# A change to a kernel

A Trainium2 kernel in raw Bass. Each change is traced through the code before it is run; then its result is given, and at the end why.

## The inputs

From the reference program:

~~~python
D_MODEL = 1024
BATCH = 1
SEQ = 512
DEPTH = 2
DEC_BATCH = 8
DEC_SEQ = 4
PAST_LEN = 1024
PAGE_SIZE = 128
N_BRANCH = 4
D_BR = D_MODEL // N_BRANCH
HEAD_DIM = 64
N_HEADS = D_BR // HEAD_DIM
CONV_W = 3
POOL_WINDOWS = (2, 4, 8, 16)
POOL_GROUP = D_BR // len(POOL_WINDOWS)
POOL_CTX = max(POOL_WINDOWS) - 1
RANK_W = D_MODEL // 16
RANK_A = D_MODEL // 16
RANK_G = D_MODEL // 8
D_CONV_IN = 3 * D_BR
D_RWKV_IN = 3 * D_BR + RANK_W + RANK_A + RANK_G
D_POOL_IN = D_BR
D_SB_IN = 3 * D_BR
D_IN = D_CONV_IN + D_RWKV_IN + D_POOL_IN + D_SB_IN
IN_SPLITS = (D_CONV_IN, D_CONV_IN + D_RWKV_IN, D_CONV_IN + D_RWKV_IN + D_POOL_IN)
RWKV_SPLITS = (D_BR, 2 * D_BR, 3 * D_BR, 3 * D_BR + RANK_W, 3 * D_BR + RANK_W + RANK_A)
D_FF = ((8 * D_MODEL // 3 + 127) // 128) * 128
N_MOD = 9
SB_BLOCK = 128
SB_BIAS_INIT = -8.0
EPS = 1e-6
LNX_EPS = 64e-5
kernel_name = 'hybrid_conv_rwkv7_pool_stickbreak_step'
~~~

The reference program's inputs, by name, type and shape:

~~~text
x_prompt: float32 [1, 512, 1024]
x_sample: float32 [8, 4, 1024]
c_prompt: float32 [1, 1024]
c_sample: float32 [8, 1024]
cache_k: float32 [2, 80, 128, 4, 64]
cache_v: float32 [2, 80, 128, 4, 64]
page_table: int32 [8, 8]
state_conv: float32 [2, 8, 2, 256]
state_shift: float32 [2, 8, 1024]
state_wkv: float32 [2, 8, 4, 64, 64]
state_pool: float32 [2, 8, 15, 256]
ada_w: float32 [2, 1024, 9216]
ada_b: float32 [2, 9216]
norm_g: float32 [2, 3, 1024]
w_ffn_up: float32 [2, 2, 1024, 5632]
w_ffn_down: float32 [2, 2, 2816, 1024]
w_in: float32 [2, 1024, 2816]
conv_w: float32 [2, 3, 256]
rwkv_mu: float32 [2, 1024]
rwkv_w0: float32 [2, 256]
rwkv_w2: float32 [2, 64, 256]
rwkv_a0: float32 [2, 256]
rwkv_a2: float32 [2, 64, 256]
rwkv_g2: float32 [2, 128, 256]
rwkv_k_k: float32 [2, 256]
rwkv_k_a: float32 [2, 256]
rwkv_r_k: float32 [2, 256]
rwkv_lnx_g: float32 [2, 256]
rwkv_lnx_b: float32 [2, 256]
pool_w: float32 [2, 4, 64, 64]
pool_scale: float32 [2, 256]
q_norm_g: float32 [2, 64]
k_norm_g: float32 [2, 64]
sb_bias: float32 [2, 4]
w_gate: float32 [2, 4, 1024, 1024]
w_branch: float32 [2, 4, 256, 1024]
w_out: float32 [2, 1024, 1024]
~~~

## The kernel

This version passes the check below. Parts that the changes do not touch are left out, as marked.

~~~python
from contextlib import ExitStack
import numpy as np
import concourse.bass as bass
from concourse import mybir
F32 = mybir.dt.float32
I32 = mybir.dt.int32
ALU = mybir.AluOpType
ACT = mybir.ActivationFunctionType
P = 128
D_MODEL, DEPTH = 1024, 2
KT = D_MODEL // P
TP, NSEQ, TD = 512, 8, 4
# ... lines 13 to 15 left out
NTT = TP // P
# ... lines 17 to 35 left out
(BLK, TRI, CAUS, CNEG) = [MASKS + P * i for i in range(4)]
# ... lines 37 to 44 left out
NCST = SEQM + NSEQ
def constants():
# ... lines 47 to 50 left out
    for at, m in ((IDENT, i == j), (ONES, i >= 0), (BLK, same(HD)), (TRI, i >= j), (CAUS, i < j)):
# ... lines 52 to 56 left out
    c[:, CNEG:CNEG + P] = np.where(i < j, 0.0, NEG)
# ... lines 58 to 63 left out
    earlier = (seq[:, None] == k // TD) & (k % TD < q[:, None])
# ... lines 65 to 75 left out
ADAB, NG, MU, CW, W0, A0, KK_, KA, RK, LG, LB, PSC, QN, KN, SBB = (
# ... lines 77 to 89 left out
        return {"M1": (1, 2), "M2": (3, 10), "M6": (4, 9), "M7": (5, 11), "M5": (6, 12), "M4": (7, 13),
                "M3": (8, 14)}[name][q]
    return 7 * q + ("M1", "M6", "M2", "M7", "M5", "M4", "M3").index(name) + 1
SEG = {0: (0, 0, 512), 1: (1, 0, 384), 2: (2, 0, 256), 3: (1, 384, 128)}
OFF = {kt: 512 * b + c for kt, (b, c, _) in SEG.items()}
BRANCH_ORDER = (2, 0, 3, 1)
BRANCH_ROWS = (4, 0, 6)
FILLS = 48
ADA_FIRST, ADA_UP = 8, 28
CHUNK = 4
assert ADA_FIRST + ADA_UP == 9 * CHUNK
ADA_AT = [[] for _ in range(FT)]
for _i in range(ADA_UP):
    ADA_AT[3 * (_i // CHUNK) + (min(_i % CHUNK, 2) if _i < 6 * CHUNK else _i % CHUNK)].append(_i)
UP_PLACE = [q + sum(len(a) for a in ADA_AT[0:q]) for q in range(FT)]
ADA_PLACE = {i: UP_PLACE[q] + 1 + j for q in range(FT) for j, i in enumerate(ADA_AT[q])}
CHUNK_DONE = {q: a[-1] // CHUNK + 2 for q, a in enumerate(ADA_AT) if a[-1] % CHUNK == CHUNK - 1}
DOWN_CHUNKS = ((0, 4), (4, 4), (8, 3))
DOWN = 4 * len(DOWN_CHUNKS)
SEVEN = ("down0", "out", "down1")
SEVEN_CHUNKS = (DOWN_CHUNKS, ((0, 4),), DOWN_CHUNKS)
IN_UNITS = 4 + 7 * 10
STAGES = [("ada", ADA_FIRST, ADA_FIRST), ("up0", FT + ADA_UP, FT + ADA_UP),
          ("down0", DOWN, DOWN), ("in", 11, IN_UNITS), ("gate", 24, 2 * FILLS), ("gate_b", 8, 8),
          ("out", 4, 4), ("up1", FT, FT), ("down1", DOWN, DOWN)]
UNIT0, UNITS = {}, 0
for _n, _k in (("up0", FT), ("down0", DOWN), ("gate_b", 4), ("out", 4), ("up1", FT), ("down1", DOWN)):
    UNIT0[_n] = UNITS
    UNITS += _k
PART0, _at = {}, 0
for _n, _, _k in STAGES:
    PART0[_n] = _at
    _at += _k
PARTS = _at
LOAD0, LOADS = {}, 0
for _n, _k, _ in STAGES:
    LOAD0[_n] = LOADS
    LOADS += _k
TURNS_AT = {("in", 4): (0,), ("in", 8): (1, 2), ("in", 9): (3,), ("in", 10): (4,), ("gate", 0): (5,),
            ("gate", 1): (6,), ("gate", 2): (7,)}
def load_number(l, stage, i):
    return l * LOADS + LOAD0[stage] + i
def up_place(f, q):
    return UP_PLACE[q] if f == 0 else q
def unit_of(stage, i):
    return UNIT0[stage] + i
def in_half(n):
    j, c, hf = n // 4, n // 2 % 2, n % 2
    return (j, c, hf) if j else (j, hf, c)
# ... lines 139 to 146 stand in the diff
    if stage == "ada":
        k = n + 1
    elif stage == "in":
        k = 4 + 7 * n
    elif stage == "gate":
        k = n // 2 * 8 + 7 + n % 2
# ... lines 153 to 159 stand in the diff
    def upto(self, layer, n):
        return layer * (self.per_layer * self.unit) + (n * self.unit + self.credit)
def build(nc, xT, cT, cst_d, lp_d, pages_d, w_ada, w_up, w_down, w_in, w_gate, w_branch, w_out,
          cache_d, o_y, o_k, o_v, o_conv, o_shift, o_wkv, o_pool):
    ctx = ExitStack()
    with ctx:
        def sb(name, shape, dt=F32):
            return ctx.enter_context(nc.sbuf_tensor(name, shape, dt))
        def signal(name, per_layer, credit=0, unit=1):
            return Signal(ctx.enter_context(nc.semaphore(name)), per_layer, credit, unit)
        x = sb("x", [P, KT, T])
        u = sb("u", [P, KT, T])
        proj = sb("proj", [P, NIN, T])
        y = sb("y", [P, KT, T])
        ring = sb("ring", [P, R, PANEL])
        masked_room = sb("masked_room", [P, 16 * P])
        cst = sb("cst", [P, NCST])
        lp = sb("lp", [P, NLP])
        mod = sb("mod", [P, 72, 9])
        mod_a = sb("mod_a", [P, 24, 9])
        csil = sb("csil", [P, KT, 32])
        stage_out = sb("stage_out", [P, 2 * 18 + 8 * 9 + 2 * 9 * CTX])
        pages = sb("pages", [1, NSEQ * NPAGE], I32)
        ws = sb("ws", [P, 10760])
        hid, merged = proj, proj
        so_conv = stage_out[:, 0:36].rearrange("p (f n) -> p f n", f=2)
        so_shift = stage_out[:, 36:108].rearrange("p (f n) -> p f n", f=8)
        so_pool = stage_out[:, 108:378].rearrange("p (f n) -> p f n", f=2)
        def halves_of(v):
            return v.rearrange("p (a n) -> p a n", a=2)
        def carve(at, *shape):
            n = int(np.prod(shape))
            v = ws[:, at:at + n]
            if len(shape) == 2:
                v = v.rearrange("p (a b) -> p a b", a=shape[0])
            if len(shape) == 3:
                v = v.rearrange("p (a b c) -> p a b c", a=shape[0], b=shape[1])
            if len(shape) == 4:
                v = v.rearrange("p (a b c d) -> p a b c d", a=shape[0], b=shape[1], c=shape[2])
            return v, at + n
        CR = 4 * 1024
        cache, at = carve(0, 4, 4, 256)
        sq, at1 = carve(at, 2, T)
        rs, at1 = carve(at1, T)
        gt, at1 = carve(at1, 2, T)
        ptmp, at1 = carve(at1, T)
        wsum1, at1 = carve(at1, 4, 4, P)
        early, at1 = carve(at1, 4, HALF)
        assert at1 <= 10760, at1
# ... lines 209 to 219 left out
        NZ = 1280
# ... lines 221 to 226 left out
        zb, at1 = carve(at1, NZ)
        sp, at1 = carve(at1, NZ)
        sa, at1 = carve(at1, NZ)
# ... lines 230 to 233 left out
        own4, own2, own1 = sa[:, 0:512], sa[:, 512:768], sa[:, 768:896]
# ... lines 235 to 287 left out
        ps = ctx.enter_context(nc.psum_tensor("ps", [P, 8, 512], F32))
        x_room = nc.dram_tensor("x_room", (P, KT, T), F32).ap()
        in_tsum = x[:, :, :].rearrange("p a (b n) -> p (a b) n", n=HALF).rearrange("p (s k) n -> p s k n", s=4)
        def in_wsum(panel):
            tiles = {7: proj[:, 12:14, :], 8: proj[:, 14:16, :], 9: proj[:, 18:20, :], 10: proj[:, 20:22, :]}
            room = tiles[panel] if panel in tiles else y[:, 2 * (1 - panel % 2):2 * (1 - panel % 2) + 2, :]
# ... lines 294 to 317 left out
        def settled(bank=None):
            if bank is None:
                nc.vector.memset(pause_col(), 0.0)
            else:
                nc.tensor.matmul(ps[:, bank, 0:1], cst[:, ONES:ONES + P], cst[:, 0:1], start=True, stop=True)
        def col(at, n=1):
            return lp[:, at:at + n]
# ... lines 325 to 328 left out
        def across(v, n):
            return v.unsqueeze(1).to_broadcast([v.shape[0], n, v.shape[1]])
# ... lines 331 to 397 left out
        at_dve = signal("att_vector", 4 * 3)
# ... lines 399 to 407 left out
        rw_pe = signal("rwkv_tile_products", NTT * RW_PE)
        rw_dve = signal("rwkv_tile_vector", NTT * RW_DVE)
        rw_act = signal("rwkv_tile_scalar", NTT * RW_ACT)
# ... lines 411 to 416 left out
        vec = signal("vector_chain", VEC_LINKS)
        act_own = signal("scalar_chain", ACT_LINKS)
# ... lines 419 to 426 left out
        def _(sp_):
# ... lines 428 to 431 left out
            def source(stage, l, i, s):
# ... lines 433 to 443 left out
                if stage.startswith("gate"):
                    first = 12 if stage == "gate_b" else 0
                    return (w_branch if i % 2 else w_gate)[l * 16 + (first + i // 2)]
# ... lines 447 to 457 left out
            for l in range(DEPTH):
                sp_.wait_ge(mix_done.sem, mix_done.upto(l, 0))
                sp_.wait_ge(wkv_stored.sem, wkv_stored.upto(l, 0))
                for stage, n, _ in STAGES:
                    for i in range(n):
# ... lines 463 to 466 left out
                        if stage == "ada" and i == 2:
                            if l == 0:
                                sp_.dma_start(cst[:, 0:MASKS], cst_d[:, 0:MASKS]).then_inc(const_loaded.sem, 16)
                            sp_.dma_start(lp[:, 0:NVEC], lp_d[l][:, 0:NVEC]).then_inc(lp_loaded.sem, 16)
                        if stage == "up0" and i == 3:
                            if l == 0:
                                sp_.dma_start(cst[:, MASKS:NCST], cst_d[:, MASKS:NCST]).then_inc(mask_loaded.sem, 16)
# ... lines 474 to 486 left out
            sp_.wait_ge(y_stored.sem, 16)
            sp_.wait_ge(stored.sem, stored.upto(DEPTH, 0))
            sp_.wait_ge(kv_stored.sem, kv_stored.upto(DEPTH, 0))
            sp_.wait_ge(wkv_stored.sem, wkv_stored.upto(DEPTH, 0))
        @block.gpsimd
        def _(pool):
            pool.dma_start(pages[:, :], pages_d).then_inc(pages_loaded.sem, 16)
            pool.wait_ge(pages_loaded.sem, 16)
            for l in range(DEPTH):
                def cache_loads(first, last):
                    for n0 in range(first, last, 4):
                        numbers = [[page_number(pool, n, pg) for pg in range(4)] for n in (n0, n0 + 1)]
                        for n in (n0, n0 + 1):
                            pool.wait_ge(cache_used.sem, cache_used.upto(l, n - 3))
                            for pg in range(4):
                                pool.dma_start(cache[:, n % 4, pg, :], page(l, n, numbers[n % 4][pg]))\
                                    .then_inc(cache_loaded[n % 4].sem, 16)
                def block_sums(stage, place, unit, n):
                    slot, sums = panel_wait(pool, l, stage, place), wsum[unit % 2][:, :, 0:n]
                    w = ring[:, slot, 0:512 * n].rearrange("p (k m) -> p k m", k=2 * n)
                    a11, a12, a21, a22 = w[:, 0:n, 0:P], w[:, n:2 * n, 0:P], w[:, 0:n, P:256], w[:, n:2 * n, P:256]
                    if l or unit >= 2:
                        free = 7 * (unit - 2) + 7
                        if unit - 2 in (UNIT0["up0"], UNIT0["up1"]):
                            free = 7 * (unit - 2) + up_product(0, "M3")
                        pool.wait_ge(wi_pe.sem, wi_pe.upto(l, free))
                    nc.gpsimd.tensor_tensor(sums[:, 0], a21, a22, ALU.add).then_inc(w_sums.sem, 1)
                    nc.gpsimd.tensor_tensor(sums[:, 2], a11, a21, ALU.subtract).then_inc(w_sums.sem, 1)
                    pool.wait_ge(w_sums.sem, w_sums.upto(l, 4 * unit + 1))
                    nc.gpsimd.tensor_tensor(sums[:, 1], sums[:, 0], a11, ALU.subtract).then_inc(w_sums.sem, 1)
                    pool.wait_ge(w_sums.sem, w_sums.upto(l, 4 * unit + 3))
                    nc.gpsimd.tensor_tensor(sums[:, 3], a12, sums[:, 1], ALU.subtract).then_inc(w_sums.sem, 1)
                def weight_sums(f):
                    for q in range(FT):
                        if f and q == 0:
                            pool.wait_ge(x_done.sem, x_done.upto(l, 16))
                        if q == 1:
                            pool.wait_ge(t_sums.sem, t_sums.upto(l, 4 * f + 3))
                        block_sums(f"up{f}", up_place(f, q), unit_of(f"up{f}", q), 4)
                    for i in range(DOWN):
                        block_sums(f"down{f}", i, unit_of(f"down{f}", i), DOWN_CHUNKS[i % 3][1])
                def in_blocks(panel):
                    slot = panel_wait(pool, l, "in", panel)
                    w = ring[:, slot, :].rearrange("p (k m) -> p k m", k=KT)
                    return w[:, 0:4, 0:P], w[:, 4:8, 0:P], w[:, 0:4, P:256], w[:, 4:8, P:256]
                def in_three_sums(panel):
                    a11, a12, a21, a22 = in_blocks(panel)
                    sums, at = in_wsum(panel), 3 * (panel - 1)
                    if panel > 2:
# ... lines 536 to 541 stand in the diff
                    pool.wait_ge(in_three.sem, in_three.upto(l, at + 2))
                    nc.gpsimd.tensor_tensor(sums[:, 0], a21, a11, ALU.subtract).then_inc(in_three.sem, 1)
                def in_fourth_sum(panel):
                    a11, a12, a21, a22 = in_blocks(panel)
                    pool.wait_ge(part.sem, part.upto(l, PART0["in"] + in_unit(panel, "M2") + 1))
                    pool.wait_ge(in_three.sem, in_three.upto(l, 3 * panel))
                    nc.gpsimd.tensor_tensor(a12, a12, in_wsum(panel)[:, 0], ALU.subtract).then_inc(in_fourth.sem, 1)
                weight_sums(0)
                pool.wait_ge(x_done.sem, x_done.upto(l, 8))
                in_three_sums(1)
                cache_loads(0, 4)
                pool.wait_ge(in_tok.sem, in_tok.upto(l, 4))
                in_three_sums(2)
                for panel in (1, 2):
                    in_fourth_sum(panel)
                    in_three_sums(panel + 2)
                in_fourth_sum(3)
                for to, at, ready in ((k_turned, P_K, kn_ready), (q_turned, P_Q, qp_done)):
                    pool.wait_ge(ready.sem, ready.upto(l, 1))
                    for a in (0, HD):
                        pool.dma_start(to[a:a + HD, :, :], proj[HD - a:P - a, at:at + 2, 0:TP])\
                            .then_inc(qk_turned.sem, 16)
                in_three_sums(5)
                cache_loads(4, 8)
                in_fourth_sum(4)
                in_three_sums(6)
                cache_loads(8, 12)
                in_fourth_sum(5)
                cache_loads(12, 16)
                in_three_sums(7)
                for panel in (6, 7, 8):
                    in_fourth_sum(panel)
                    cache_loads(4 * panel - 8, 4 * panel - 4)
                    in_three_sums(panel + 2)
                cache_loads(28, 32)
                in_fourth_sum(9)
                in_fourth_sum(10)
                pool.wait_ge(part.sem, part.upto(l, PART0["in"] + IN_UNITS))
                pool.wait_ge(x_kept.sem, x_kept.upto(l, 4))
                pool.dma_start(x[:, :, :], x_room).then_inc(x_back.sem, 16)
                pool.wait_ge(gn_dve.sem, gn_dve.upto(l, 1))
                for p in range(4):
                    block_sums("gate_b", 2 * p, unit_of("gate_b", p), 4)
                for p in range(4):
                    block_sums("out", p, unit_of("out", p), 4)
                weight_sums(1)
        @block.tensor
        def _(pe_):
            def mm(out, lhsT, rhs, start=True, stop=True, skip=False):
                return nc.tensor.matmul(out, lhsT, rhs, start=start, stop=stop, skip_group_check=skip)
            def cmat(at, n=P, rows=P):
                return cst[0:rows, at:at + n]
            def tile(b, w, c0, rhs, k0=0, nk=KT, ks=256, first=True, last=True):
                for k in range(nk):
                    for hf in range(2):
                        m = mm(ps[:, 2 * b + hf, 0:HALF], w[:, k * ks + c0:k * ks + c0 + P],
                               rhs[:, k0 + k, hf * HALF:hf * HALF + HALF],
                               start=first and k == 0, stop=last and k == nk - 1)
                return m
            def panel(l, stage, i):
                return panel_wait(pe_, l, stage, i)
            def sum_squares(l, n):
                if n:
                    pe_.wait_ge(dn_act.sem, dn_act.upto(l, 4 * n))
                elif l:
# ... lines 607 to 635 left out
            def ffn(l, f):
                if f:
                    sum_squares(l, 2)
                else:
                    for n in range(ADA_FIRST):
# ... lines 641 to 644 left out
                        modulation(l, panel(l, "ada", n), n)
                        if n % CHUNK == CHUNK - 1:
                            turn_modulation(l, n // CHUNK)
                def product(bank, w, v, first, frees=False, u0=None):
                    for k in range(4):
                        if u0 is not None:
                            wait_u(l, 2 * f, u0 + k + 1)
                        m = mm(ps[:, bank, 0:HALF], w(k), v(k), start=first and k == 0, stop=k == 3, skip=True)
# ... lines 653 to 655 left out
                for q in range(FT):
# ... lines 657 to 668 left out
                    if q == 0:
                        panel(l, f"up{f}", place)
                        product(bx, w(0, 0), tok(0, 0), True, u0=0)
                        s1 = panel(l, f"up{f}", up_place(f, 1))
# ... lines 673 to 675 left out
                    if q >= 2:
                        panel(l, f"up{f}", place)
# ... lines 678 to 701 left out
                    if f == 0:
                        for i in ADA_AT[q]:
                            modulation(l, panel(l, "up0", ADA_PLACE[i]), ADA_FIRST + i)
                seven(l, 2 * f)
            def seven(l, d):
                f, chunks, half_rows = d // 2, SEVEN_CHUNKS[d], (DOWN_K, 4, DOWN_K)[d]
                def free_bank(p, j):
# ... lines 709 to 716 left out
                    elif d == 1:
# ... lines 718 to 721 left out
                    elif p == 1:
                        pe_.wait_ge(mod_act.sem, mod_act.upto(l, 9))
                    elif j == 0:
                        pe_.wait_ge(mod_done.sem, mod_done.upto(l, 8 + f))
                    elif j in (1, 4):
# ... lines 727 to 729 left out
                for p in range(4):
                    for c, (k0, n) in enumerate(chunks):
# ... lines 732 to 753 left out
                        panel(l, SEVEN[d], place)
# ... lines 755 to 773 left out
            def last_gates(l, fill):
                def product(bank, w, v, first, frees=False):
                    for k in range(4):
                        m = mm(ps[:, bank, 0:HALF], w(k), v(k), start=first and k == 0, stop=k == 3, skip=True)
# ... lines 778 to 780 left out
                for p in range(4):
                    unit = unit_of("gate_b", p)
                    s, sums = panel(l, "gate_b", 2 * p), wsum[unit % 2]
# ... lines 784 to 821 left out
                    sb = panel(l, "gate_b", 2 * p + 1)
# ... lines 823 to 825 left out
            for l in range(DEPTH):
# ... lines 827 to 835 left out
                def block(unit):
                    j, i = 1 + (unit - 4) // 7, (unit - 4) % 7
                    s, sums = load_number(l, "in", j) % R, in_wsum(j)
                    if i == 0:
                        panel(l, "in", j)
# ... lines 841 to 857 left out
                def half(n):
                    if True:
                        j, c, hf = in_half(n)
                        if n % 4 == 0:
                            panel(l, "in", j)
# ... lines 863 to 898 left out
                def fill(f, a=0, b=10):
# ... lines 900 to 902 left out
                    for j in range(a, b):
                        gate = j < KT
                        if j in (0, KT) and f % 4 == 0:
                            panel(l, "gate", 2 * g + j // KT)
# ... lines 907 to 920 left out
                def scores(h):
# ... lines 922 to 925 left out
                    for kt in range(NTT):
                        b, c0, w = SEG[kt]
                        if h and kt % 2:
                            m = mm(ps[:, b, c0:c0 + w], k_turned[other, ft, kt * P:kt * P + P], q_turned[other, ft, kt * P:TP])
                        else:
                            m = mm(ps[:, b, c0:c0 + w], proj[own, P_K + ft, kt * P:kt * P + P],
                                   proj[own, P_Q + ft, kt * P:TP])
# ... lines 933 to 965 left out
                for h in range(NH):
                    po = HD * (h % 2)
                    pe_.wait_ge(at_dve.sem, at_dve.upto(l, 3 * h + 2))
                    def within(kt):
                        b, c0, w = SEG[kt]
                        mm(ps[:, b, c0:c0 + w], cmat(TRI), sp[:, OFF[kt]:OFF[kt] + w], start=True, stop=kt == NTT - 1,
                           skip=True)
                    def behind(kt):
                        b, c0, w = SEG[kt]
                        return mm(ps[:, b, c0 + P:c0 + w], cmat(CAUS if kt else ONES),
                                  sp[:, OFF[kt + 1]:OFF[kt + 1] + w - P], start=False, stop=True, skip=True)
# ... lines 977 to 986 left out
                    if h < NH - 1:
                        pe_.wait_ge(at_dve.sem, at_dve.upto(l, 3 * h + 3))
# ... lines 989 to 993 left out
                    for kt in (3, 2, 1, 0):
                        w = SEG[kt][2]
                        m = mm(ps[po:po + HD, 3, TP - w:TP], vtok[:, kt, h * HD:h * HD + HD],
                               sa[:, OFF[kt]:OFF[kt] + w], start=kt == 3, stop=kt == 0, skip=True)
                    m.then_inc(at_pe.sem, 1)
                    blocks_in(*BEHIND_VALUES[h])
# ... lines 1000 to 1006 left out
                for j in range(4):
                    m = mm(ps[group(j), 6, :], newT[0:TS, group(j)], across(vtok[0:TS, 4, :], 2), start=True,
                           stop=False, skip=True)
                m.then_inc(se_pe.sem, 1)
                for turn in range(4):
                    cache_values(turn)
                    blocks_in(*BEHIND_PAGES[turn])
# ... lines 1014 to 1065 left out
                def turn_chunks(b, v):
                    for h in range(NH):
                        for c in range(2):
                            rows = slice(CH * c, CH * c + CH)
                            m = mm(ps[rows, b, h * CH:h * CH + CH], v[rows, h, :],
                                   cst[rows, IDENT + CH * c:IDENT + CH * c + CH])
# ... lines 1072 to 1082 left out
                for tt in range(NTT):
# ... lines 1084 to 1247 left out
        def _(act):
            own = [0]
            def link(layer, ins):
                own[0] += 1
                ins.then_inc(act_own.sem, 1)
                act.wait_ge(act_own.sem, act_own.upto(layer, own[0]))
# ... lines 1254 to 1268 left out
            def seven(l, d):
                chunks = len(SEVEN_CHUNKS[d])
                for p in range(4):
# ... lines 1272 to 1274 left out
                    elif d == 1:
# ... lines 1276 to 1288 left out
            def norm(l, n):
# ... lines 1290 to 1296 left out
                link(l, f(halves(rs[:, :]), ps[:, SUM_BANK[n]:SUM_BANK[n] + 2, 0:HALF], ACT.Ln, scale=1.0 / D_MODEL, bias=cst[:, BIAS:BIAS + 1]))
# ... lines 1298 to 1330 left out
            for l in range(DEPTH):
# ... lines 1332 to 1338 left out
                def log_of_sum(i, b):
                    scale, at = (1.0, BIAS + 1) if i < 2 else (1.0 / HD, BIAS)
                    return f(halves(sqk[:, i, :]), pair(b), ACT.Ln, scale=scale, bias=cst[:, at:at + 1])
# ... lines 1342 to 1363 left out
                act.wait_ge(at_dve.sem, at_dve.upto(l, 1))
                log1p_exp(zb[:, :], sa[:, :], None).then_inc(at_act.sem, 1)
                for h in range(NH):
                    act.wait_ge(at_dve.sem, at_dve.upto(l, 3 * h + 3))
                    f(sa[:, :], sa[:, :], ACT.Exp).then_inc(at_act.sem, 1)
                    if h < NH - 1:
                        act.wait_ge(at_dve.sem, at_dve.upto(l, 3 * h + 4))
                        act.wait_ge(at_pe.sem, at_pe.upto(l, 3 * h + 4))
                        log1p_exp(zb[:, :], sa[:, :], None).then_inc(at_act.sem, 1)
# ... lines 1373 to 1391 left out
                for ft in range(2):
                    m = f(halves(y[:, 4 + ft, :]), pair(ft), ACT.Identity, scale=col(PSC + ft))
# ... lines 1394 to 1404 left out
                for ft in range(2):
                    m = f(halves(bv[:, ft, :]), pair(ft), ACT.Sigmoid, bias=col(A0 + ft))
                m.then_inc(rp_act.sem, 1)
                f(halves(e1[:, 0, :]), pair(3), ACT.Sigmoid, bias=col(W0)).then_inc(rp_act.sem, 1)
                gates(2, 3)
                act.wait_ge(rp_pe.sem, rp_pe.upto(l, 2))
                f(halves(e1[:, 1, :]), pair(3), ACT.Sigmoid, bias=col(W0 + 1)).then_inc(rp_act.sem, 1)
# ... lines 1412 to 1424 left out
                for tt in range(NTT):
# ... lines 1426 to 1473 left out
                for ft in range(2):
                    m = f(halves(e2[:, ft, :]), pair(ft), ACT.Ln, scale=1.0 / HD, bias=cst[:, BIAS + 2:BIAS + 3])
# ... lines 1476 to 1496 left out
                assert own[0] == ACT_LINKS, ("ACT_LINKS", own[0])
        @block.vector
        def _(dve):
            V = nc.vector
            own = [0]
            def link(layer, ins):
                own[0] = own[0] + 1
                ins.then_inc(vec.sem, 1)
                dve.wait_ge(vec.sem, vec.upto(layer, own[0]))
            def tt_(out, a, b, op):
                return V.tensor_tensor(out, a, b, op)
            def stt(out, a, s, b, op0, op1):
                return V.scalar_tensor_tensor(out=out, in0=a, scalar=s, in1=b, op0=op0, op1=op1)
            def ts(out, a, s1, op0, s2=None, op1=ALU.bypass):
                return V.tensor_scalar(out, a, s1, s2, op0, op1)
            MUL, ADD, SUB, MAX = ALU.mult, ALU.add, ALU.subtract, ALU.max
# ... lines 1513 to 1535 left out
            def first_hidden_sums(l, n, a, b):
                if a == 0:
                    dve.wait_ge(h_done.sem, h_done.upto(l, n * FT + DOWN_K + 4))
                for j in range(a, b):
# ... lines 1540 to 1547 left out
                    m = tt_(to, minuend, taken, SUB)
                    if k == 3 or (i, k) == (3, 2):
                        m.then_inc(h_sums.sem, 1)
            def hidden_sums(l, n, c, i):
# ... lines 1552 to 1557 left out
                if i == 0:
                    dve.wait_ge(h_done.sem, h_done.upto(l, n * FT + DOWN_K + k0 + nk))
                    dve.wait_ge(wi_pe.sem, wi_pe.upto(l, 7 * unit_of(f"up{n}", FT - 1) + 7))
                    tt_(sums(0), block(0, HALF), block(0, 0), SUB).then_inc(h_sums.sem, 1)
                elif i == 1:
                    dve.wait_ge(h_sums.sem, h_sums.upto(l, ready + 1))
                    tt_(sums(1), block(1, HALF), sums(0), SUB).then_inc(h_sums.sem, 1)
                elif i == 2:
                    tt_(sums(2), block(1, HALF), block(0, HALF), SUB).then_inc(h_sums.sem, 1)
                else:
                    dve.wait_ge(h_sums.sem, h_sums.upto(l, ready + 2))
                    tt_(sums(3), block(1, 0), sums(1), SUB).then_inc(h_sums.sem, 1)
            def seven(l, d):
                gate, chunks = (16, 40, 64)[d], len(SEVEN_CHUNKS[d])
                squares_next = d < 2 or l + 1 < DEPTH
                def add_prompt(m, hf, v):
                    a, b = hf * HALF, HALF if hf == 0 else TP
                    return stt(x[:, m, a:b], v[:, 0:b - a], mod[:, gate + m, 0:1], x[:, m, a:b], MUL, ADD)
# ... lines 1576 to 1624 left out
            def modulation_factors(l, chunks, norms, gates):
                dve.wait_ge(mod_done.sem, mod_done.upto(l, chunks))
                for n in norms:
                    m = stt(mod_a[:, 8 * n:8 * n + 8, :], mod[:, 24 * n + 8:24 * n + 16, :], 1.0,
                            over(lp[:, NG + 8 * n:NG + 8 * n + 8], 9), ADD, MUL)
                for g in gates:
                    m = ts(mod[:, g:g + 8, :], mod[:, g:g + 8, :], 0.5, MUL)
# ... lines 1632 to 1636 left out
            def ffn(l, n):
# ... lines 1638 to 1641 left out
                tt_(tsum[:, 0], b12, b11, SUB).then_inc(t_sums.sem, 1)
                dve.wait_ge(up_done.sem, up_done.upto(l, U0[2 * n] + 8))
                dve.wait_ge(t_sums.sem, t_sums.upto(l, 4 * n + 1))
                tt_(tsum[:, 1], b22, tsum[:, 0], SUB).then_inc(t_sums.sem, 1)
                tt_(tsum[:, 2], b22, b12, SUB).then_inc(t_sums.sem, 1)
                for q in range(FT):
# ... lines 1648 to 1661 left out
                    if q == 0:
                        dve.wait_ge(t_sums.sem, t_sums.upto(l, 4 * n + 2))
                        tt_(tsum[:, 3], b21, tsum[:, 1], SUB).then_inc(t_sums.sem, 1)
# ... lines 1665 to 1690 left out
            def pooling(l):
# ... lines 1692 to 1706 left out
                outputs(l, 50, 51)
                tt_(s4[:, :, 0:524], s2[:, :, 0:524], s2[:, :, 2:526], ADD)
                link(l, tt_(s4s[:, :, :, :], s2s[:, :, :, 0:16], s2s[:, :, :, 2:18], ADD))
                outputs(l, 51, 52)
                tt_(s8[:, 0:520], s4[:, 1, 0:520], s4[:, 1, 4:524], ADD)
                link(l, tt_(s8s[:, :, :, :], s4s[:, :, :, 0:12], s4s[:, :, :, 4:16], ADD))
                outputs(l, 52, 53)
                tt_(s16[:, 0:512], s8[:, 0:512], s8[:, 8:520], ADD)
                link(l, tt_(s16s[:, :, :, :], s8s[:, :, :, 0:4], s8s[:, :, :, 8:12], ADD))
                outputs(l, 53, 54)
# ... lines 1717 to 1719 left out
                for ft, po, sp_, ss_, w in groups:
                    r = slice(po, po + 64)
                    tt_(fix[r, ft, :], sp_[r, 0:16], cst[r, INVC + 16 * ft:INVC + 16 * ft + 16], MUL)
                    stt(pd[r, ft, 16:TP], sp_[r, 16:TP], 1.0 / w, pe[r, ft, CTX + 16:CTX + TP], MUL, SUB)
                    m = stt(seqs(pd[:, ft, TP:T])[r], ss_[r], 1.0 / w, pes[r, ft, :, CTX:CTX + TD], MUL, SUB)
                    if w == 4:
                        outputs(l, 54, 55)
                link(l, m)
                tt_(pd[:, :, 0:16], fix[:, :, :], pe[:, :, CTX:CTX + 16], SUB).then_inc(pool_in.sem, 1)
                outputs(l, 55, 56)
            def conv(l):
# ... lines 1731 to 1741 left out
                outputs(l, 56, 57)
                for tap in range(3):
                    for ft in range(2):
                        w = col(CW + 2 * tap + ft)
                        yp, ys = y[:, ft, 0:TP], seqs(y[:, ft, TP:T])
                        zp_, zs_ = zc[:, ft, tap:tap + TP], zs[:, ft, :, tap:tap + TD]
                        if tap == 0:
                            ts(yp, zp_, w, MUL)
                            m = ts(ys, zs_, w, MUL)
                        else:
                            stt(yp, zp_, w, yp, MUL, ADD)
                            m = stt(ys, zs_, w, ys, MUL, ADD)
                        if ft == 0:
                            outputs(l, 57 + 2 * tap, 58 + 2 * tap)
                    link(l, m)
                    outputs(l, 58 + 2 * tap, 59 + 2 * tap)
                tt_(y[:, 0:2, :], y[:, 0:2, :], b_, MUL)
                outputs(l, 63, 64)
            def qk_norm(l):
                outputs(l, 20, 21)
                dve.wait_ge(qk_rt.sem, qk_rt.upto(l, 1))
                k, q = proj[:, P_K:P_K + 2, :], proj[:, P_Q:P_Q + 2, :]
                stt(k, k, col(KN), sqk[:, 2:4, :], MUL, MUL).then_inc(kn_ready.sem, 1)
                outputs(l, 21, 22)
                link(l, stt(q, q, col(QN), sqk[:, 0:2, :], MUL, MUL))
                outputs(l, 22, 23)
# ... lines 1768 to 1775 left out
            def bank_run(b):
                return ps[:, b:b + 3, :].rearrange("p b n -> p (b n)")[:, 0:NZ]
# ... lines 1778 to 1788 left out
                for n in range(a, b):
                    fill_merge(l, n)
            def evict(l, a, b):
                outputs(l, in_units(a), in_units(b))
            def outputs(l, a, b):
                for unit in range(a, b):
                    dve.wait_ge(part.sem, part.upto(l, PART0["in"] + unit + 1))
                    got = ps[:, 4 + unit % 2, 0:HALF]
                    if unit < 4:
                        j, c, hf = in_half(unit)
                        m = V.tensor_copy(proj[:, 2 * IN_ORDER[j] + c, hf * HALF:hf * HALF + HALF], got)
                    else:
                        j, i = 1 + (unit - 4) // 7, (unit - 4) % 7
                        c11, c12 = (proj[:, 2 * IN_ORDER[j], hf * HALF:hf * HALF + HALF] for hf in range(2))
                        c21, c22 = (proj[:, 2 * IN_ORDER[j] + 1, hf * HALF:hf * HALF + HALF] for hf in range(2))
                        if i in (1, 4, 6):
                            dve.wait_ge(in_done.sem, in_done.upto(l, unit))
                        if i == 0:
                            m = V.tensor_copy(c21, got)
                        if i == 1:
                            m = tt_(c12, c21, got, ADD)
                        if i == 2:
                            m = V.tensor_copy(c11, got)
                        if i == 3:
                            m = tt_(c22, c21, got, ADD)
                        if i == 4:
                            m = tt_(c22, c22, got, ADD)
                        if i == 5:
                            m = tt_(c21, c21, got, ADD)
                        if i == 6:
                            m = tt_(c12, c12, got, ADD)
                    m.then_inc(in_done.sem, 1)
            def in_token_sum(l, i):
                b11, b12, b21, b22 = u[:, 0:4, 0:HALF], u[:, 0:4, HALF:T], u[:, 4:8, 0:HALF], u[:, 4:8, HALF:T]
                if i == 0:
                    dve.wait_ge(x_kept.sem, x_kept.upto(l, 4))
                    dve.wait_ge(up_done.sem, up_done.upto(l, U0[1] + 16))
                    dve.wait_ge(us_done.sem, us_done.upto(l, 2))
                    tt_(in_tsum[:, 0], b12, b11, SUB).then_inc(in_tok.sem, 1)
                elif i == 1:
                    dve.wait_ge(in_tok.sem, in_tok.upto(l, 1))
                    tt_(in_tsum[:, 1], b22, in_tsum[:, 0], SUB).then_inc(in_tok.sem, 1)
                elif i == 2:
                    tt_(in_tsum[:, 2], b22, b12, SUB).then_inc(in_tok.sem, 1)
                else:
                    dve.wait_ge(in_tok.sem, in_tok.upto(l, 2))
                    tt_(in_tsum[:, 3], b21, in_tsum[:, 1], SUB).then_inc(in_tok.sem, 1)
            def attention(l):
                def logits(h):
# ... lines 1838 to 1851 stand in the diff
                        d = sp[:, OFF[kt] + P:OFF[kt] + P + w]
                        tt_(d, d, sp[:, OFF[kt + 1]:OFF[kt + 1] + w], ADD).then_inc(run_done.sem, 1)
                        if kt == 2:
# ... lines 1855 to 1865 stand in the diff
                    link(l, stt(bn[:, :], zn[:, :], 0.0, bn[:, :], MAX, ADD))
                    link(l, tt_(bn[:, :], bn[:, :], cst[:, NEWM:NEWM + TS], MUL))
                    by_key = bn[:, :].rearrange("p (s t) -> p s t", t=TD)
                    for t in (2, 1, 0):
                        link(l, tt_(by_key[:, :, t], by_key[:, :, t], by_key[:, :, t + 1], ADD))
                    link(l, V.tensor_reduce(newsum[:, :], by_key[:, :, 0], mybir.AxisListType.X, ADD))
# ... lines 1872 to 1877 stand in the diff
                logits(0)
                dve.wait_ge(se_pe.sem, se_pe.upto(l, 1))
                ts(zn[:, :], ps[:, 7, 0:TS], col(SBR), ADD).then_inc(se_dve.sem, 1)
                outputs(l, 24, 26)
                softplus(0)
                outputs(l, 26, 28)
                for h in range(NH):
                    if h < NH - 1:
                        exponents(h)
                        outputs(l, *BEHIND_SUMS[h])
                    if h < NH - 1:
                        logits(h + 1)
                        if h == 2:
                            dve.wait_ge(cache_used.sem, cache_used.upto(l, 16))
                            ts(zk, ps[:, 6:8, :].rearrange("p b n -> p (b n)"), col(SBR), ADD)\
                                .then_inc(se_dve.sem, 1)
                        a, b = BEHIND_VALUES[h]
                        outputs(l, a, a + 2)
                        softplus(h + 1)
# ... lines 1897 to 1906 stand in the diff
                dve.wait_ge(se_pe.sem, se_pe.upto(l, 3))
                pooling(l)
                conv(l)
                dve.wait_ge(kv_stored.sem, kv_stored.upto(l, 2))
                token_shift(l, 0, 64)
                outputs(l, 65, 66)
                token_shift(l, 2, 66)
                outputs(l, 67, 68)
                token_shift(l, 4, 68)
                outputs(l, 69, 70)
                dve.wait_ge(cache_used.sem, cache_used.upto(l, 32))
                link(l, tt_(own4.rearrange("p (b n) -> p b n", b=4), ps[:, 6, :].rearrange("p (b n) -> p b n", b=4),
                            over(cst[:, OWNB:OWNB + 4], P), MUL))
                link(l, tt_(own2, own4[:, 0:256], own4[:, 256:512], ADD))
                tt_(own1, own2[:, 0:P], own2[:, P:256], ADD).then_inc(se_dve.sem, 1)
                outputs(l, 70, 71)
                dve.wait_ge(se_pe.sem, se_pe.upto(l, 4))
                for a in range(2):
                    r = slice(64 * a, 64 * a + 64)
                    m = V.tensor_copy(y[r, 6:8, TP:T].rearrange("p f (s t) -> p f s t", t=TD),
                                      ps[r, 7, 0:P].rearrange("p (s f a t) -> p a f s t", f=2, a=2, t=TD)[:, a])
                m.then_inc(se_dve.sem, 1)
                outputs(l, 71, IN_UNITS)
            def token_shift(l, a, unit):
                pr = proj[:, P_RWKV:P_RWKV + 8, :]
                b, xs = a + 2, r_ if a == 0 else proj[:, P_Q + a - 2:P_Q + a, :]
                pv = pr[:, a:b, :]
                prs, xss = (v[:, :, TP:T].rearrange("p f (s t) -> p f s t", s=NSEQ) for v in (pv, xs))
                dve.wait_ge(in_done.sem, in_done.upto(l, in_units(28 + 2 * a + 4)))
                tt_(xs[:, :, 1:TP], pv[:, :, 0:TP - 1], pv[:, :, 1:TP], SUB)
                ts(xs[:, :, 0:1], pv[:, :, 0:1], -1.0, MUL)
                tt_(xss[:, :, :, 1:TD], prs[:, :, :, 0:TD - 1], prs[:, :, :, 1:TD], SUB)
                link(l, tt_(xss[:, :, :, 0], lp[:, SSHIFT + NSEQ * a:SSHIFT + NSEQ * b].rearrange(
                    "p (f s) -> p f s", f=b - a), prs[:, :, :, 0], SUB))
                outputs(l, unit, min(unit + 1, IN_UNITS))
                for j in range(a, b):
                    m = stt(xs[:, j - a, :], xs[:, j - a, :], col(MU + j), pr[:, j, :], MUL, ADD)
                if a == 6:
                    m.then_inc(rp_dve.sem, 1)
            def rwkv_pre(l):
                token_shift(l, 6, IN_UNITS)
                dve.wait_ge(rp_dve.sem, rp_dve.upto(l, 1))
                sh = proj[:, P_RWKV:P_RWKV + 8, :]
                V.tensor_copy(so_shift[:, :, 0:1], sh[:, :, TP - 1:TP])
                V.tensor_copy(so_shift[:, :, 1:9], sh[:, :, TP:T].rearrange(
                    "p f (s t) -> p f s t", s=NSEQ)[:, :, :, TD - 1]).then_inc(so_ready.sem, 1)
                merges(l, 0, 1)
                dve.wait_ge(so_ready.sem, so_ready.upto(l, 3))
                for ft in range(2):
                    m = ts(kkv[:, ft, :], k_[:, ft, :], col(KK_ + ft), MUL)
# ... lines 1957 to 1960 left out
                for ft in range(2):
                    m = ts(e2[:, ft, :], bv[:, ft, :], -1.0, ADD, col(KA + ft), MUL)
                link(l, m)
                link(l, stt(k_, e2, 1.0, k_, ADD, MUL))
                merges(l, 2, 3)
                dve.wait_ge(rp_act.sem, rp_act.upto(l, 5))
                link(l, ts(e1, e1, -float(np.exp(-0.5)), MUL))
                for ft in range(2):
                    m = V.tensor_tensor_scan(e3[:, ft, :], cst[:, SCANM:SCANM + T], e1[:, ft, :], 0.0, MUL, ADD)
# ... lines 1970 to 1972 left out
                for ft in range(2):
                    m = ts(halves(xt2[:, ft, :]), pair(ft), 1e-24, MAX)
                m.then_inc(rp_dve.sem, 1)
                for ft in range(2):
                    m = stt(bon[:, ft, :], r_[:, ft, :], col(RK + ft), k_[:, ft, :], MUL, MUL)
                m.then_inc(rp_dve.sem, 1)
                tt_(e2, e3, e1, SUB).then_inc(rp_dve.sem, 1)
# ... lines 1980 to 1991 left out
            def scaled(l, c, n, ends, split):
                V.tensor_copy(*ends)
                stt(At[:, :, 0:n], kkv[:, :, c], -1.0, e2[:, :, c], MUL, MUL)
# ... lines 1995 to 2005 left out
            def rwkv_tiles(l):
                for tt in range(NTT):
# ... lines 2008 to 2011 left out
                    def masked(o, b, n, at):
                        got = ps[:, b:b + 2, n * P:n * P + P].rearrange("p q (f n) -> p q f n", f=2)
                        mask = cst[:, at:at + CH].unsqueeze(1).unsqueeze(1).to_broadcast([P, 2, 2, CH])
# ... lines 2015 to 2029 left out
                    tt_(ME, MA, across(cst[:, ID64:ID64 + CH], NH), ADD)
# ... lines 2031 to 2074 left out
            def rwkv_sample(l):
# ... lines 2076 to 2079 left out
                def masked(o, n, at):
                    got = ps[0:TS, 0:2, n * 2 * TS:n * 2 * TS + 2 * TS].rearrange("p q (f n) -> p q f n", f=2)
                    mask = cst[0:TS, at:at + TS].unsqueeze(1).unsqueeze(1).to_broadcast([TS, 2, 2, TS])
# ... lines 2083 to 2089 left out
                tt_(small(ME), small(MA), across(cst[0:TS, IDENT:IDENT + TS], NH), ADD)
# ... lines 2091 to 2102 left out
                seqm = over(cst[0:TS, SEQM:SEQM + NSEQ], 256)
                tt_(sam[0:TS], across(sat[0:TS, :], NSEQ), seqm, MUL).then_inc(rs_dve.sem, 1)
# ... lines 2105 to 2107 left out
                tt_(sam[0:TS], across(vt[0:TS, :], NSEQ), seqm, MUL).then_inc(rs_dve.sem, 1)
# ... lines 2109 to 2114 left out
            def gate_sums(l, i):
# ... lines 2116 to 2118 left out
                if i == 0:
                    tt_(to(0), b12, b11, SUB).then_inc(g_sums.sem, 1)
                elif i == 1:
                    dve.wait_ge(g_sums.sem, g_sums.upto(l, 1))
                    tt_(to(1), b22, to(0), SUB).then_inc(g_sums.sem, 1)
                elif i == 2:
                    tt_(to(2), b22, b12, SUB).then_inc(g_sums.sem, 1)
                else:
                    dve.wait_ge(fill_sum.sem, fill_sum.upto(l, FILLS))
                    dve.wait_ge(g_sums.sem, g_sums.upto(l, 2))
                    tt_(to(3, 3), b21[:, 0:3], to(1, 3), SUB).then_inc(g_sums.sem, 1)
                    tt_(hid_sum(0, 3, 3), b21[:, 3], hid_sum(0, 1, 3), SUB).then_inc(g_sums.sem, 1)
            def last_gates(l):
# ... lines 2132 to 2135 left out
                for p in range(4):
# ... lines 2137 to 2165 left out
                    if p == 1:
                        dve.wait_ge(merge_done.sem, merge_done.upto(l, 4))
                        tt_(out_sums(0), m12, m11, SUB).then_inc(o_sums.sem, 1)
                dve.wait_ge(merge_done.sem, merge_done.upto(l, 8))
                dve.wait_ge(o_sums.sem, o_sums.upto(l, 1))
                tt_(out_sums(1), m22, out_sums(0), SUB).then_inc(o_sums.sem, 1)
                tt_(out_sums(2), m22, m12, SUB).then_inc(o_sums.sem, 1)
                dve.wait_ge(o_sums.sem, o_sums.upto(l, 2))
                tt_(out_sums(3), m21, out_sums(1), SUB).then_inc(o_sums.sem, 1)
            def group_norm(l):
# ... lines 2176 to 2178 left out
                for ft in range(2):
                    m = stt(halves(yb[:, ft, :]), pair(ft), -1.0 / HD, halves(yb[:, ft, :]), MUL, ADD)
# ... lines 2181 to 2187 left out
                for ft in range(2):
                    m = ts(yb[:, ft, :], yb[:, ft, :], col(LG + ft), MUL, col(LB + ft), ADD)
# ... lines 2190 to 2199 left out
            for l in range(DEPTH):
# ... lines 2201 to 2221 left out
                outputs(l, 23, 24)
# ... lines 2223 to 2230 left out
                assert own[0] == VEC_LINKS, ("VEC_LINKS", own[0])
# ... lines 2232 to 2306 left out
~~~

## The check

Each version is built for the chip and then run in the instruction-level simulator with its race detector on. The run must end, and the outputs must be finite and agree with the reference within bounds. A version can fail by a data race, a semaphore race, a deadlock, NaN or inf, wrong values, a read of memory that it has not written, or a refusal by the build. The simulator fills memory that was never written with NaN and refuses most reads of bytes that still belong to an earlier tile.

## Change 1, to the kernel above

~~~diff
--- before.py
+++ after.py
@@ -139,8 +139,8 @@
 def in_units(half):
     return half if half <= 4 else 4 + (7 * (half - 4) + 2) // 4
 BEHIND_SUMS = ((28, 30), (34, 36), (40, 42), (47, 49))
-BEHIND_VALUES = ((30, 34), (36, 40), (42, 47), (49, 50))
-BEHIND_PAGES = ((50, 56), (56, 62), (62, 68), (68, 71))
+BEHIND_VALUES = ((30, 34), (36, 40), (42, 47), (49, 51))
+BEHIND_PAGES = ((51, 56), (56, 62), (62, 68), (68, 71))
 def in_unit(panel, name):
     return 4 + 7 * (panel - 1) + ("M1", "M6", "M2", "M7", "M5", "M4", "M3").index(name)
 def last_part(stage, n):
@@ -153,7 +153,7 @@
     else:
         k = n + 1
     return PART0[stage] + k
-VEC_LINKS, ACT_LINKS, RW_LINKS = 145, 15, 5
+VEC_LINKS, ACT_LINKS, RW_LINKS = 137, 15, 5
 class Signal:
     def __init__(self, sem, per_layer, credit=0, unit=1):
         self.sem, self.per_layer, self.credit, self.unit = sem, per_layer, credit, unit
@@ -536,6 +536,8 @@
                         pool.wait_ge(part.sem, part.upto(l, PART0["in"] + in_unit(panel - 2, "M7") + 1))
                     if panel > 8:
                         pool.wait_ge(kv_stored.sem, kv_stored.upto(l, 2))
+                    elif panel > 6:
+                        pool.wait_ge(at_dve.sem, at_dve.upto(l, 3 * (panel - 5) + 2))
                     nc.gpsimd.tensor_tensor(sums[:, 1], a11, a21, ALU.subtract).then_inc(in_three.sem, 1)
                     pool.wait_ge(in_three.sem, in_three.upto(l, at + 1))
                     nc.gpsimd.tensor_tensor(a21, a21, a22, ALU.add).then_inc(in_three.sem, 1)
@@ -1838,14 +1840,16 @@
                     dve.wait_ge(at_pe.sem, at_pe.upto(l, 3 * h if h else 1))
                     if h:
                         dve.wait_ge(at_dve.sem, at_dve.upto(l, 3 * h))
-                    ts(zb[:, :], bank_run(0), col(SBB + h), ADD).then_inc(at_dve.sem, 1)
+                    for first, upto in ((P, 4 * P), (5 * P, 7 * P), (9 * P, NZ)):
+                        ts(zb[:, first:upto], bank_run(0)[:, first:upto], col(SBB + h), ADD)
+                    stt(zb[:, 7 * P:9 * P].rearrange("p (b n) -> p b n", b=2),
+                        bank_run(0)[:, 7 * P:9 * P].rearrange("p (b n) -> p b n", b=2), col(SBB + h),
+                        across(cst[:, CNEG:CNEG + P], 2), ADD, ADD)
+                    stt(zb[:, 0:8 * P].rearrange("p (b n) -> p b n", b=2)[:, :, 0:P], ps[:, 0:2, 0:P], col(SBB + h),
+                        across(cst[:, CNEG:CNEG + P], 2), ADD, ADD).then_inc(at_dve.sem, 1)
                 def softplus(h):
                     dve.wait_ge(at_act.sem, at_act.upto(l, 3 * h if h else 1))
-                    link(l, stt(sp[:, :], zb[:, :], 0.0, sa[:, :], MAX, ADD))
-                    for kt in range(NTT):
-                        d = sp[:, OFF[kt]:OFF[kt] + P]
-                        m = tt_(d, d, cst[:, CAUS:CAUS + P], MUL)
-                    m.then_inc(at_dve.sem, 1)
+                    stt(sp[:, :], zb[:, :], 0.0, sa[:, :], MAX, ADD).then_inc(at_dve.sem, 1)
                     dve.wait_ge(at_dve.sem, at_dve.upto(l, 3 * h + 2))
                     for kt in (2, 1):
                         w = SEG[kt][2] - P
@@ -1855,11 +1859,7 @@
                             dve.wait_ge(run_done.sem, run_done.upto(l, 2 * h + 1))
                 def exponents(h):
                     dve.wait_ge(at_pe.sem, at_pe.upto(l, 3 * h + 2))
-                    link(l, tt_(sa[:, :], zb[:, :], bank_run(0), SUB))
-                    for kt in range(NTT):
-                        d = sa[:, OFF[kt]:OFF[kt] + P]
-                        m = tt_(d, d, cst[:, CNEG:CNEG + P], ADD)
-                    m.then_inc(at_dve.sem, 1)
+                    tt_(sa[:, :], zb[:, :], bank_run(0), SUB).then_inc(at_dve.sem, 1)
                 def sample_softplus():
                     dve.wait_ge(se_act.sem, se_act.upto(l, 1))
                     stt(bk, zk, 0.0, bk, MAX, ADD)
@@ -1872,6 +1872,7 @@
                     link(l, tt_(bk[:, 0:1], bk[:, 0:1], newsum[:, :], ADD))
                 def sample_exponents():
                     link(l, V.tensor_tensor_scan(bk, cst[:, ONES:ONES + 1].to_broadcast([P, 1024]), bk, 0.0, MUL, ADD))
+                    outputs(l, 49, 50)
                     tt_(zk, zk, bk, SUB)
                     link(l, tt_(zn[:, :], zn[:, :], bn[:, :], SUB))
                     tt_(zn[:, :], zn[:, :], cst[:, NEWN:NEWN + TS], ADD).then_inc(se_dve.sem, 1)
@@ -1897,10 +1898,11 @@
                         outputs(l, a + 2, b)
                         if h == 2:
                             exponents(3)
+                            outputs(l, 47, 48)
                             sample_softplus()
-                            outputs(l, 47, 48)
+                            outputs(l, 48, 49)
                             sample_exponents()
-                            outputs(l, 48, 50)
+                            outputs(l, 50, 51)
                 dve.wait_ge(se_pe.sem, se_pe.upto(l, 2))
                 V.tensor_copy(bk[:, 512:1024], ps[:, 7, :])
                 V.tensor_copy(newT[0:TS, :], ps[0:TS, 0, 0:P]).then_inc(se_dve.sem, 1)
~~~

### Trace

1. The hunks, in order.
   - BEHIND_VALUES[3] becomes (49, 51) and BEHIND_PAGES[0] becomes (51, 56). This changes which PE slot issues unit 50.
   - VEC_LINKS goes from 145 to 137.
   - `in_three_sums`: Pool waits on `at_dve` for panels 7 and 8.
   - `logits`: one `ts` becomes three `ts` and two `stt`, from PSUM banks 0-2 and CNEG into `zb`.
   - `softplus`: the link and the CAUS product go; one `stt` increments `at_dve`.
   - `exponents`: the link and the CNEG add go; one `tt_` increments `at_dve`.
   - `sample_exponents`: `outputs(l, 49, 50)` is added.
   - The h == 2 tail: outputs are now 47, then 48, then (49 inside), then `outputs(l, 50, 51)`.

2. Link count. `softplus` runs for four heads and loses one link each; `exponents` runs for four heads and loses one link each. That is 8, and 145 - 8 = 137. The assert on `own[0]` holds, since `outputs` makes no link.

3. Does `logits` cover all of `zb`? OFF is 0, 512, 1024 and 896 for kt = 0, 1, 2, 3, so in units of P the diagonal blocks are 0, 4, 8 and 7. The `ts` ranges write blocks 1-3, 5-6 and 9. The first `stt` writes 7 and 8. The second takes `zb[:, 0:8P]` as two rows of 512 and keeps columns 0:P, so blocks 0 and 4, against `ps[:, 0:2, 0:P]`, the same two. All ten are written once. Each `stt` has one PSUM input (the Trainium skill's PSUM page allows VectorE only one tensor input from there), and the output is fp32 SBUF. It closes.

4. Is CNEG loaded before logits(0) of layer 0? It sits in the MASKS DMA beside BLK. The query and key norms need per-head sums before the attention; their PE lines are left out, so that path cannot be quoted. The old kernel read CAUS from the same DMA in softplus(0), and nothing printed between logits(0) and softplus(0) waits on `mask_loaded`. No fault shows in the printed lines.

5. Do masked values stay right? For a masked cell z is near NEG, `stt(..., 0.0, sa, MAX, ADD)` gives 0 plus log(1 + a vanished exponential), which is 0, as the CAUS product gave. The run sum `d += sp[OFF[kt+1]...]` then takes zeros for masked keys. In `exponents`, NEG minus a finite sum goes through Exp to 0. The mathematics agrees.

6. Semaphore values of `at_dve`: logits 3h+1, softplus 3h+2, exponents 3h+3, still three per head and twelve per layer. For h = 0: 1, 2, 3; h = 2: 7, 8, 9; h = 3: 10, 11, 12. The increment sits on the last instruction of each group, and the skill's PSUM page describes the VectorE queue as strict FIFO. `softplus` waits 3h+2 before its run sums read `sp`, and logits(h+1) waits 3h+3 before it overwrites `zb`. The removed links only separated the removed mask operations.

7. Can Pool's new waits deadlock? Panel 7 waits for 8, softplus(2). Before it DVE evicts units up to 37. Those lie in panel 5 (units 32-38), whose three sums and fourth sum come earlier in Pool's order. Panel 8 waits for 11, softplus(3), behind units up to 43 in panel 6 (39-45); Pool has issued in_three_sums(6) and in_fourth_sum(6) by then, the latter needing part of unit 41, which PE issues in (40, 42). ACT's wait `at_pe` 3h+4 = 10 is signalled before blocks 42-46. No cycle appears.

8. Now units against evictions. PE issues 49 and 50 after the values of head 3, then 51-55 in the first page turn. Each unit u writes bank 4 + u % 2, and DVE must evict each unit once.
   - Old DVE list: 44-46, 47, 48-49 in `attention`, then `pooling` prints `outputs(l, 50, 51)`, 51, 52, 53, 54, 55; `conv` goes on with 56.
   - New DVE list: 47, 48, 49, 50 in `attention` at h == 2, and then `pooling(l)`.

   Is the `outputs(l, 50, 51)` of `pooling` changed? No hunk touches `pooling`, so unit 50 is evicted twice.

9. What the second eviction does. Unit 50: (50 - 4) = 46, j = 1 + 46 // 7 = 7, i = 46 % 7 = 4. The code is `tt_(c22, c22, got, ADD)`, `got = ps[:, 4, 0:256]`. Its wait for `part` of unit 50 and its wait `in_done` >= 50 are both long met, so nothing holds it. The first eviction raised `in_done` to 51. The second reads bank 4 again and adds into c22 again, raising `in_done` to 52 although unit 51 is not evicted.

10. What may PE do meanwhile? `pooling` begins after `se_pe` 3, whose increment is on the newT products just before `cache_values(0)` and `blocks_in(51, 56)`. PE's bank-free wait is left out, but with two banks alternating it must let unit 52 into bank 4 once unit 50 is evicted, at `in_done` 51. That count is met by the first eviction, in `attention`. So PE's write of unit 52 into bank 4 and DVE's second read of bank 4 have no edge between them. This is a same-bank access on all partitions, which the skill's PSUM page treats as a collision between TensorE and VectorE.

11. The surplus also stays. From the second eviction on, `in_done` is one ahead: the value 52 that should mean unit 51 has left bank 5 is reached early, so unit 53 may overwrite bank 5 before unit 51 is read. Later pairs in the layer have the same hole, and layer 1 begins one high. Even with a lucky order, c22 of panel 7 would hold the M5 product twice.

12. Ranking. The masking rewrite and the Pool waits look sound. The duplicated eviction of unit 50 is certain in layer 0. Its first consequence is an unordered PSUM read beside PE's next write to the bank, with the early credit for bank 5 right behind it. Wrong values would appear only at the output comparison, after the race detector has seen the accesses. The forecast is a data race in PSUM banks 4 and 5.

Verdict before the run: it fails with a data race (chance of passing: 4 in 100).

### Result

The version failed with a data race.

~~~text
PsumBankConflict: PSUM bank conflict (core 0): DVE READ(ps) and the earlier PE WRITE(ps) both use PSUM bank 4, partitions 0-31, and nothing orders them: the earlier instruction is PE instruction #1613 and engine DVE is only synchronized with PE instructions through #1589.
Prior Instruction I-8393 :  PE Matmult out=[dt.float32@ps_set+2048:[[4096, 128], [1, 272]]] in=[dt.float32@u_set+4080:[[4352, 128], [1, 272]], dt.float32@ring_set+3840:[[8192, 128], [1, 128]]] start_tensor_calc=False stop_tensor_calc=True tile_size=(128, 128) tile_position=(0, 0)  update:S[part_done]++1
Current Instruction I-20402 : DVE TensorTensor wait:S[projection_outputs]>=50 out=[dt.float32@proj_set+5168:[[11968, 128], [1, 272]]] in=[dt.float32@proj_set+5168:[[11968, 128], [1, 272]], dt.float32@ps_set+2048:[[4096, 128], [1, 272]]] op=AluOpType.add  update:S[projection_outputs]++1
~~~

## Trying a fix

Steps 8 to 10 found it. DVE I-20402 is the repeated unit-50 add: bank 4, `projection_outputs` >= 50, `proj` offset 5168, second half of tile 9. PE I-8393 is unit 52's last product. Dropping `pooling`'s eviction keeps the earlier one that the change intended.

~~~diff
--- before.py
+++ after.py
@@ -1707,5 +1707,4 @@
                 tt_(s2[:, :, 0:526], pe[:, :, 0:526], pe[:, :, 1:527], ADD)
                 link(l, tt_(s2s[:, :, :, :], pes[:, :, :, 0:18], pes[:, :, :, 1:19], ADD))
-                outputs(l, 50, 51)
                 tt_(s4[:, :, 0:524], s2[:, :, 0:524], s2[:, :, 2:526], ADD)
                 link(l, tt_(s4s[:, :, :, :], s2s[:, :, :, 0:16], s2s[:, :, :, 2:18], ADD))
~~~

Units 50 to 73 are then evicted once each, so `in_done` agrees again with the banks that PE reuses. No link goes, so 137 stands. The line before the removed one is left out; the s4 and s8 steps suggest it is a link that already orders s2. The remaining risk is a hidden fault in layer 1, where the new waits and the masked logits run beside other work, or wrong values. Chance of passing: 85 in 100.

The patched version passed the check.

The pass bears out the cause: the patch cures it, adds no order and keeps the change's earlier eviction of unit 50. It gives up only the eviction slot ahead of the s4 sums in `pooling`. The printed `outputs` calls show no other unit evicted twice. That I-8393 belongs to unit 52 rests on left-out PE lines. The try is wrong that the line before the removed one is left out: its diff prints that line, the `link` on the `s2s` sum, which follows the `s2` sum and comes before the s4 sums. The patched version was not run on a chip.

## Why change 1 failed

The PSUM page of the Trainium skill decides the case: two engines on one bank and quadrant need an order between them. Before the change, one eviction per unit kept the count true to the banks that had been read.

A chip would be harmed (not run): that page gives `PSUM_COLLISION`, status 1004 and wrong read data if the accesses overlap. Even without overlap, a second addition spoils c22.

The trace in hindsight. The forecast of a data race was right, though the run stopped at bank 4 and showed nothing of bank 5. Step 8 decided it by finding `pooling`'s surviving `outputs(l, 50, 51)`; steps 9 and 10 followed it to bank 4. Step 9 is false in "`got = ps[:, 4, 0:256]`": the code reads `0:HALF`, and the message shows 272 columns. Step 10 rested on PE's left-out bank wait and step 4 on the left-out norm products. The surplus `in_done` credit of step 11 goes with the repeated eviction in the patched version. Its pass also settles, for the simulator only, the masking rewrite, the doubt about CNEG's load and the absence of a deadlock from Pool's waits.

To carry over. When a change moves evictions that free PSUM banks by count, list every unit across all functions that evict, including unchanged ones, and check that each appears exactly once.
